# A change to a kernel

A Trainium2 kernel in raw Bass. Each change is traced through the code before it is run; then its result is given, and at the end why.

## The inputs

From the reference program:

~~~python
D_MODEL = 1024
BATCH = 1
SEQ = 256
DEPTH = 1
D_MIX = D_MODEL
D_ATT = D_MIX // 2
ATT_HEAD_DIM = 64
ATT_HEADS = D_ATT // ATT_HEAD_DIM
D_MLSTM = D_MIX - D_ATT
MLSTM_HEADS = 4
MLSTM_HEAD_DIM = D_MLSTM // MLSTM_HEADS
IN_WIDTH = 3 * D_ATT + 4 * D_MLSTM + 2 * MLSTM_HEADS
MOBA_BLOCK = 256
MOBA_TOPK = 3
MOBA_Q_CHUNK = 32
ROPE_THETA = 10000.0
MLSTM_CHUNK = 128
CONV_WIDTH = 4
N_GROUPS = 4
EXPERTS_PER_GROUP = 8
N_EXPERTS = N_GROUPS * EXPERTS_PER_GROUP
TOP_K_EXPERTS = 2
D_EXPERT = 512
MOE_BLOCK_ROWS = 256
NORM_EPS = 1e-6
NEG_INF = -1e30
DEPTH_2 = 2
N_MEM = 256
EPS = 1e-6
SEQ_WIDTH = 2 * D_MODEL
XA_HEADS = 4
XA_HEAD_DIM = D_MODEL // XA_HEADS
XA_WIDTH = XA_HEADS * XA_HEAD_DIM
MIX_WIDTH = SEQ_WIDTH + XA_WIDTH
GLA_HEADS = 4
GLA_DK = (D_MODEL // 2) // GLA_HEADS
GLA_DV = SEQ_WIDTH // GLA_HEADS
GLA_RANK = 16
GLA_TAU = 16.0
GLA_CHUNK = 64
S5_GROUP = 16
S5_GROUPS = SEQ_WIDTH // S5_GROUP
S5_STATE = 64
S5_CHUNK = 128
S5_DT_MIN = 1e-3
S5_DT_MAX = 1e-1
def setup_inputs(seed=0):
    out = dict(first_inputs(seed))
    for name, value in second_inputs(seed + 1).items():
        if name != "x":
            out[name + "_2"] = value
    return out
def setup_inputs(seed=0):
    import zlib
    import numpy as np
    out = dict(_drawn_inputs(seed))
    spreads = {}
    factors = {'norm1_g': 5.428,
     'conv_b': 8.0,
     'attn_out_g': 7.101,
     'mlstm_out_g': 8.0,
     'norm2_g': 3.912,
     'b_rg': 8.0,
     'b_re': 7.808,
     'norm_w_2': 3.109,
     'mem_norm_w_2': 8.0,
     'gla_gate_bias_2': 2.916,
     'gla_out_norm_w_2': 6.811,
     's5_lam_re_2': 200.0,
     's5_b_glu_2': 64.0,
     'final_norm_w_2': 22.489,
     's5_lam_im_2': 25.304,
     's5_log_step_2': 27.68,
     's5_b_re_2': 35.664,
     's5_b_im_2': 35.544,
     's5_c_re_2': 35.08,
     's5_c_im_2': 35.136}
    for name, (base, spread) in spreads.items():
        noise = np.random.default_rng([zlib.crc32(name.encode()), seed]).standard_normal(out[name].shape)
        drawn = base * np.exp(spread * noise) if base else spread * noise
        out[name] = jnp.asarray(drawn.astype(out[name].dtype))
    for name, factor in factors.items():
        out[name] = (out[name] * factor).astype(out[name].dtype)
    return out
~~~

## The kernel

This version passes the check below. Parts that the changes do not touch are left out, as marked.

~~~python
from contextlib import ExitStack
import numpy as np
import concourse.bass as bass
from concourse import mybir
F32 = mybir.dt.float32
I32 = mybir.dt.int32
U32 = mybir.dt.uint32
ALU = mybir.AluOpType
ACT = mybir.ActivationFunctionType
AX = mybir.AxisListType.X
P = 128
TOK = 256
TT = TOK // P
D = 1024
# ... lines 15 to 20 stand in the diff
TWO_PI = 2.0 * np.pi
TWO_PI_A = 6.28125
TWO_PI_B = float(np.float32(int((TWO_PI - TWO_PI_A) * 2 ** 21) / 2 ** 21))
TWO_PI_C = float(np.float32(TWO_PI - TWO_PI_A - TWO_PI_B))
ROUND = 12582912.0
N_ADA, N_IN, N_OUT, N_EXP = 12, 7, 2, 32
# ... lines 27 to 34 stand in the diff
T_S5_OUT = T_GLU + 8
# ... lines 36 to 44 stand in the diff
COLS = {}
_at = 0
for _name, _n in (("c", 8), ("b_ada", 32), ("norm1_g", 8), ("norm2_g", 8), ("conv_w", 32), ("conv_b", 8),
# ... lines 48 to 50 left out
N_COLS = _at
ROWS = {}
_at = 0
for _name, _n in (("b_g1", 1024), ("b_g2", 1024), ("attn_out_g", 512), ("mlstm_out_g", 512), ("norm_f_g", 1024),
                  ("b_router", 36), ("gla_bias", 512), ("gla_out_g", 512), ("final_norm", 1024)):
# ... lines 56 to 58 left out
class Core:
    def __init__(self, nc, ctx, dram):
        self.nc, self.ctx, self.dram = nc, ctx, dram
        self.ring = self.sb("ring", [P, RING, TILE])
        self.const = self.sb("const", [P, N_CONST])
        self.cols = self.sb("cols", [P, N_COLS])
        self.rows = self.sb("rows", [P, N_ROWS])
        self.x = self.sb("x", [P, TT, D])
        self.hT = self.sb("hT", [P, KD, TOK])
# ... lines 68 to 72 left out
        self.ps = ctx.enter_context(nc.psum_tensor("ps", [P, 8, 512], F32))
        self.stage_sems = None
        self.landed = [self.sem(f"weights_landed_{j}") for j in range(RING)]
        self.tile_done = self.sem("tile_done")
        self.stage_sems = []
    def sb(self, name, shape, dt=F32, ctx=None):
        return (ctx or self.ctx).enter_context(self.nc.sbuf_tensor(name, shape, dt))
    def sem(self, name):
        if self.stage_sems is None:
            return self.ctx.enter_context(self.nc.semaphore(name))
        self.stage_sems.append(self.nc.alloc_semaphore(name))
        return self.stage_sems[-1]
# ... lines 85 to 88 left out
    def c(self, name):
        a, b = CONSTS[name]
        return self.const[:, a:b]
# ... lines 92 to 99 left out
    def wait_tile(self, pe, n):
        pe.wait_ge(self.landed[n % RING], 16 * (n // RING + 1))
def bc(ap, axis, n):
    ap = ap.unsqueeze(axis)
    shape = list(ap.shape)
# ... lines 105 to 112 stand in the diff
    body = (n1 - n0) // RING
    if body > 1:
        with sp.Fori(0, body) as i:
            for j in range(RING):
                sp.wait_ge(k.tile_done, i * RING + (n0 + j - (RING - 1)))
                sp.dma_start(k.ring[:, (n0 + j) % RING, :],
                             k.dram["weights"][bass.ds(i * RING + (n0 + j), 1)].rearrange("a p n -> (a p) n")
                             ).then_inc(k.landed[(n0 + j) % RING], 16)
# ... lines 121 to 123 left out
def tm_tile(k, pe, n, lhs, out, k0=0):
# ... lines 125 to 127 left out
        for kk in range(KD):
            last = pe.matmul(out[:, t, :], lhs[:, k0 + kk, t * P:(t + 1) * P], w[:, kk, :],
                             start=(kk == 0), stop=(kk == KD - 1))
    last.then_inc(k.tile_done, 1)
def fm_tile(k, pe, n, rhs, out, k0=0):
# ... lines 133 to 135 left out
        for kk in range(KD):
            last = pe.matmul(out[:, f, :], w[:, kk, f * P:(f + 1) * P], rhs[:, k0 + kk, :],
                             start=(kk == 0), stop=(kk == KD - 1))
    last.then_inc(k.tile_done, 1)
# ... lines 140 to 144 left out
class NormT:
    def __init__(self, k, name, x, ctx, xn):
# ... lines 147 to 149 left out
        self.summed = k.sem(f"{name}_squares_summed")
        self.rstd_ready = k.sem(f"{name}_rstd_ready")
        self.scaled = k.sem(f"{name}_scaled")
        self.turned = k.sem(f"{name}_turned")
        self.done = k.sem(f"{name}_done")
    def act(self, act):
        for t in range(TT):
            act.activation(self.xn[:, t, :], self.x[:, t, :], ACT.Square,
                           accum_out=self.ss[:, t:t + 1]).then_inc(self.summed, 1)
    def pool(self, pool):
        pool.wait_ge(self.summed, TT)
        rsqrt_mean(self.k, pool, self.rstd[:], self.ss[:], D).then_inc(self.rstd_ready, 1)
# ... lines 162 to 169 left out
    def dve_out(self, dve, out, scale, shift=None):
        dve.wait_ge(self.turned, KD)
        src = self.k.ps[:, 0:4, :].rearrange("p b (f t) -> p (b f) t", f=2)
        for f in range(KD):
            dve.tensor_scalar(out[:, f, :], src[:, f, :], scale[:, f:f + 1],
                              None if shift is None else shift[:, f:f + 1], ALU.mult,
                              *(() if shift is None else (ALU.add,))).then_inc(self.done, 1)
# ... lines 177 to 180 left out
    return pool.tensor_tensor(out=out, in0=out, in1=k.c("minus_half")[:, 0:n], op=ALU.pow)
# ... lines 182 to 205 left out
def stage_modulation(k):
    nc, d = k.nc, k.dram
    with ExitStack() as ctx:
# ... lines 209 to 222 left out
        small_in, rows_in, x_in, mem_in, pos_in = (k.sem(s) for s in ("small_in", "rows_in", "x_in", "mem_in", "pos_in"))
        cexp_ready, csil_ready, row_out, angles_ready, tables_ready, cols_done = (
            k.sem(s) for s in ("cexp_ready", "csil_ready", "gate_rows_out", "angles_ready", "tables_ready", "cols_done"))
        mod_ps, row_ps = k.ps[:, 6, :], k.ps[:, 4:6, :]
        with nc.Block() as block:
            @block.sync
            def _(sp):
                sp.dma_start(k.cols[:], d["cols"]).then_inc(small_in, 16)
                sp.dma_start(k.const[:], d["consts"]).then_inc(small_in, 16)
                for n in range(RING):
                    sp.dma_start(k.ring[:, n, :], d["weights"][n]).then_inc(k.landed[n], 16)
                sp.dma_start(pos[:], d["positions"]).then_inc(pos_in, 16)
                sp.dma_start(mem[:], d["mem"]).then_inc(mem_in, 16)
                sp.dma_start(k.x[:], d["x"]).then_inc(x_in, 16)
                sp.dma_start(k.rows[:], d["rows"].partition_broadcast(P)).then_inc(rows_in, 16)
                stream(k, sp, T_ADA, T_ADA + N_ADA)
            @block.scalar
            def _(act):
                act.wait_ge(small_in, 32)
                act.activation(cexp[:], k.col("c", 0, KD), ACT.Exp, scale=-1.0).then_inc(cexp_ready, 1)
                act.wait_ge(mem_in, 16)
                norm_m.act(act)
                act.wait_ge(x_in, 16)
                norm_x.act(act)
                act.wait_ge(angles_ready, 2)
                act.activation(k.sin[:], red[:], ACT.Sin).then_inc(tables_ready, 1)
                act.activation(k.cos[:], redc[:], ACT.Sin).then_inc(tables_ready, 1)
            @block.gpsimd
            def _(pool):
                norm_m.pool(pool)
                norm_x.pool(pool)
            @block.vector
            def _(dve):
# ... lines 256 to 263 left out
                dve.sem_inc(row_out, 1)
# ... lines 265 to 268 left out
                    dve.tensor_scalar(ang[:, t, :], k.c("inv_freq"), posf[:, t:t + 1], None, ALU.mult)
# ... lines 270 to 276 left out
                for half, gate in enumerate(("b_g1", "b_g2")):
                    for j in range(2):
                        dve.wait_ge(k.tile_done, 6 * half + 5 + j)
# ... lines 280 to 321 left out
        def _(sp):
            sp.dma_start(a["w_gate"][:], k.dram["w_gate"]).then_inc(wg_in, 16)
            stream(k, sp, T_IN, T_IN + N_IN)
# ... lines 325 to 465 left out
def stage_conv(k, a):
    nc = k.nc
    with ExitStack() as ctx:
        acc = k.sb("conv_acc", [P, KD, TOK], ctx=ctx)
# ... lines 470 to 481 left out
            def _(pool):
                pool.memset(q4[:], 0.0).then_inc(arow, 1)
# ... lines 484 to 556 left out
            def _(pe):
                pe.wait_ge(m_ready, 1)
                pe.wait_ge(e_ready, 1)
                for t in range(TT):
                    last = pe.transpose(k.ps[:, t, 0:P], q4[:, t * P:(t + 1) * P], k.c("ident"))
                last.then_inc(quads_ready, 1)
def stage_mlstm(k, a):
    nc = k.nc
    with ExitStack() as ctx:
# ... lines 566 to 571 left out
        a_bc, masked, d_exp, s_raw, s_ready, kt, kw_ready, c_done, c_out, num0, num1, inter = (
            k.sem(s) for s in ("a_bc", "d_masked", "d_exp", "s_raw", "s_ready", "k_turned", "kw_ready", "c_done", "c_out",
# ... lines 574 to 579 left out
        acc = lambda i, h: k.ps[:, i + h // 2, 256 * (h % 2):256 * (h % 2) + 129]
# ... lines 581 to 609 left out
            def _(act):
                act.wait_ge(masked, 1)
                for h in range(4):
                    for t in range(TT):
                        s = slice(t * P, (t + 1) * P)
                        last = act.activation(dm[:, h, s], dm[:, h, s], ACT.Exp, bias=b_col(h, t))
                last.then_inc(d_exp, 1)
# ... lines 617 to 621 left out
                    last = dve.tensor_tensor(dm[:, :, s], abc[:, :, s], bc(k.c("causal_t"), 1, 4), ALU.add)
# ... lines 623 to 655 left out
def stage_out_projection(k, a):
    nc = k.nc
    with ExitStack() as ctx:
# ... lines 659 to 666 left out
        squares, rstd_ready, sig_exp, mix_ready, mix_turned, mixT_ready, x_ready, logits, router_in = (
            k.sem(s) for s in ("mix_squares", "head_rstd_ready", "sig_exp", "mix_ready", "mix_turned", "mixT_ready",
                               "x_ready", "logits_done", "router_in"))
        tps = k.ps[:, 0:4, :].rearrange("p b (f t) -> p (b f) t", f=2)
        groups = ((0, 512, 64, 0, 8, "attn_out_g"), (512, 1024, 128, 8, 12, "mlstm_out_g"))
        with nc.Block() as block:
# ... lines 673 to 679 stand in the diff
                act.wait_ge(x_ready, 1)
                norm.act(act)
            @block.gpsimd
# ... lines 683 to 688 left out
                    last = pool.tensor_tensor(out=rstd[:, t, :], in0=rstd[:, t, :], in1=k.c("minus_half")[:, 0:12],
                                              op=ALU.pow)
# ... lines 691 to 693 left out
            def _(dve):
# ... lines 695 to 717 left out
                for n in range(N_OUT):
                    dve.wait_ge(k.tile_done, T_OUT + n + 1)
# ... lines 720 to 728 left out
            def _(pe):
# ... lines 730 to 735 left out
                pe.wait_ge(norm.done, KD)
                pe.wait_ge(router_in, 16)
                for t in range(TT):
                    for kk in range(KD):
                        last = pe.matmul(k.ps[:, 4 + t, 0:36], k.hT[:, kk, t * P:(t + 1) * P], w_router[:, kk, :],
# ... lines 741 to 764 stand in the diff
                dve.drain()
                dve.tensor_copy(g8[:, :, 0:4], a["logits"][:, :, 0:4])
                dve.drain()
# ... lines 768 to 770 left out
                for t in range(TT):
                    dve.max_index(gi[:, t, :], gm[:, t, :], g8[:, t, :])
                    dve.tensor_scalar(ge[:, t, :], a["logits"][:, t, 0:4], gm[:, t, 0:1], None, ALU.subtract)
                dve.drain()
# ... lines 775 to 781 stand in the diff
                                      a["logits"][:, t, 4:36].rearrange("p (g e) -> p g e", g=4),
                                      bc(gmask[:, t, :], 2, 8), ALU.mult)
                dve.drain()
                dve.tensor_scalar(gmask[:], gmask[:], -NEG, NEG, ALU.mult, ALU.add)
# ... lines 786 to 790 left out
                for t in range(TT):
                    dve.max(et[:, t, :], em[:, t, :])
                dve.drain()
                for t in range(TT):
                    dve.max_index(ei[:, t, :], et[:, t, :], em[:, t, :])
# ... lines 796 to 801 stand in the diff
                dve.drain()
                dve.tensor_tensor(w1[:], w1[:], gs[:], ALU.mult)
                dve.drain()
                dve.reciprocal(w1[:], w1[:])
                dve.drain()
# ... lines 807 to 878 stand in the diff
        xn = k.sb("xn2", [P, TT, D], ctx=ctx)
        f = NormT(k, "norm_f", k.x, ctx, xn)
        g = NormT(k, "gla_norm", k.x, ctx, xn)
        x_ready, x_normed = k.sem("moe_added"), k.sem("x_normed")
        with nc.Block() as block:
            @block.vector
            def _(dve):
                dve.tensor_tensor(a["moe"][:], a["moe"][:], bc(k.row("b_g2"), 1, TT), ALU.mult)
                dve.drain()
                dve.tensor_tensor(k.x[:], k.x[:], a["moe"][:], ALU.add).then_inc(x_ready, 1)
# ... lines 889 to 897 left out
            def _(act):
                act.wait_ge(x_ready, 1)
                f.act(act)
                act.wait_ge(x_normed, 1)
                g.act(act)
            @block.gpsimd
            def _(pool):
                f.pool(pool)
                g.pool(pool)
            @block.tensor
            def _(pe):
                g.pe(pe)
def first_block(k):
    stage_modulation(k)
    with ExitStack() as ctx:
        a = {
# ... lines 914 to 918 left out
            "gate_rows": k.sb("gate_rows", [4, 2, TOK], ctx=ctx),
            "a_rows": k.sb("a_rows", [4, TOK], ctx=ctx),
            "gcol": k.sb("gcol", [P, TT, P], ctx=ctx),
# ... lines 922 to 933 stand in the diff
        stage_first_end(k, a)
def stage_tiles(k, name, first, specs, sp_extra=None, pe_extra=None, dve_extra=None):
    outs = {e: k.sem(f"{name}_out_{e}") for e in ("dve", "act")}
    nth = [sum(s[3] == spec[3] for s in specs[:m + 1]) for m, spec in enumerate(specs)]
    with k.nc.Block() as block:
        @block.sync
        def _(sp):
            if sp_extra:
                sp_extra(sp)
            stream(k, sp, first, first + len(specs))
        @block.tensor
        def _(pe):
            for m, (kind, src, k0, _engine, _write) in enumerate(specs):
                if m >= 3:
                    pe.wait_ge(outs[specs[m - 3][3]], nth[m - 3])
                if kind == "tm":
                    tm_tile(k, pe, first + m, src, pair(k, m), k0)
                else:
                    fm_tile(k, pe, first + m, src, pair_fm(k, m), k0)
            if pe_extra:
                pe_extra(pe)
        def write_out(engine, which):
            for m, (kind, _src, _k0, owner, write) in enumerate(specs):
                if owner == which:
                    engine.wait_ge(k.tile_done, first + m + 1)
                    write(engine, pair(k, m) if kind == "tm" else pair_fm(k, m)).then_inc(outs[which], 1)
        @block.vector
        def _(dve):
            write_out(dve, "dve")
            if dve_extra:
                dve_extra(dve)
        @block.scalar
        def _(act):
            write_out(act, "act")
# ... lines 968 to 976 left out
def stage_gla_gate(k, a):
    with ExitStack() as ctx:
# ... lines 979 to 983 left out
        r_done, rT_ready, g_pre, abs_ready, log_ready, g_ready, cum_done, exp_done, dec_ready, turned = (
            k.sem(s) for s in ("r_done", "rT_ready", "g_pre", "g_abs_ready", "g_log_ready", "g_ready", "cum_done",
                               "decay_exp_done", "decayed", "gla_turned"))
        q, key = a["qk"][:, :, 0:512], a["qk"][:, :, 512:1024]
        with k.nc.Block() as block:
# ... lines 989 to 1011 left out
            def _(act):
# ... lines 1013 to 1020 left out
                act.activation(a["decay"][:], k.ps[:, 6, 0:16], ACT.Exp).then_inc(exp_done, 1)
            @block.vector
            def _(dve):
# ... lines 1024 to 1035 left out
                dve.wait_ge(exp_done, 1)
# ... lines 1037 to 1043 left out
def stage_gla(k, a):
    HT = TOK // 2
    with ExitStack() as ctx:
# ... lines 1047 to 1049 left out
        att_done, att_ready, upd_done, state_ready, tile_out, o_ready, o_copied, summed, rstd_ready, o_normed, turned, gated = (
            k.sem(s) for s in ("att_done", "att_ready", "state_update_done", "state_ready", "o_tile_out", "o_ready",
# ... lines 1052 to 1055 left out
        with k.nc.Block() as block:
            @block.tensor
            def _(pe):
# ... lines 1059 to 1078 left out
                for t in range(TT):
# ... lines 1080 to 1090 left out
                    last.then_inc(o_ready, 1) if t else pe.sem_inc(o_ready, 1)
# ... lines 1092 to 1131 left out
            def _(act):
                act.wait_ge(tile_out, 1)
                act.wait_ge(o_copied, 1)
                for t in range(TT):
                    for h in range(4):
                        i = 4 * t + h
                        act.activation(junk[:], v[:, t, h * 512:(h + 1) * 512], ACT.Square,
                                       accum_out=ss[:, i:i + 1]).then_inc(summed, 1)
                        act.drain()
            @block.gpsimd
            def _(pool):
                pool.wait_ge(summed, 8)
                rsqrt_mean(k, pool, rstd[:], ss[:], 512).then_inc(rstd_ready, 1)
def stage_memory_attention(k, a, name):
    with ExitStack() as ctx:
# ... lines 1147 to 1150 left out
        scored, max_ready, exp_done, p_ready, turned, pT_ready, out_done = (
# ... lines 1152 to 1178 left out
            def _(act):
                act.wait_ge(max_ready, 1)
                for i in range(8):
                    last = act.activation(p[:, i, :], s_ps[:, i, :], ACT.Exp, bias=mx[:, i:i + 1], scale=1.0 / 16.0,
                                          accum_out=rs[:, i:i + 1])
                last.then_inc(exp_done, 1)
# ... lines 1185 to 1203 left out
def gla_layer(k):
    with ExitStack() as ctx:
        sb = lambda n, s: k.sb(n, s, ctx=ctx)
        a = {"zT": sb("gla_zT", [P, 24, TOK])}
        with ExitStack() as mid:
            sm = lambda n, s: k.sb(n, s, ctx=mid)
            a |= {"xqT": sm("gla_xqT", [P, 8, TOK]), "kmT": sm("gla_kmT", [P, 8, TOK]), "vm": sm("gla_vm", [P, TT, 1024])}
            with ExitStack() as inner:
# ... lines 1212 to 1215 left out
                def load(sp):
                    sp.dma_start(a["w_rank"][:], k.dram["w_rank"]).then_inc(low_in, 16)
                    sp.dma_start(a["w_up"][:], k.dram["w_up"]).then_inc(low_in, 16)
                    sp.wait_ge(low_in, 32)
# ... lines 1220 to 1241 left out
        def _(act):
            norm.act(act)
        @block.gpsimd
        def _(pool):
            norm.pool(pool)
        @block.vector
        def _(dve):
            norm.dve_scale(dve)
            norm.dve_out(dve, k.hT, gain)
        @block.tensor
        def _(pe):
            norm.pe(pe)
# ... lines 1254 to 1256 left out
        sb = lambda name, w: k.sb(name, [P, w], ctx=ctx)
# ... lines 1258 to 1265 left out
            def _(sp):
                for dst, name in ((lr, "lam_re_f"), (li, "lam_im_f"), (ls, "log_step_f"), (lrs, "lam_re_s"),
                                  (lis, "lam_im_s"), (lss, "log_step_s")):
                    sp.dma_start(dst[:], k.dram[name]).then_inc(lam_in, 16)
            @block.scalar
            def _(act):
                act.wait_ge(lam_in, 96)
                act.activation(dt[:], ls[:], ACT.Exp)
                act.activation(lss[:], lss[:], ACT.Exp).then_inc(dt_ready, 1)
                act.wait_ge(args_ready, 1)
                act.activation(mag[:], mag[:], ACT.Exp)
                act.activation(a["decay"][:], a["decay"][:], ACT.Exp)
                act.activation(s[:], th[:], ACT.Sin)
                act.activation(c[:], c[:], ACT.Sin).then_inc(trig_ready, 1)
# ... lines 1280 to 1316 left out
def stage_s5_scan(k, a):
    with ExitStack() as ctx:
        sb = lambda name, s: k.sb(name, s, ctx=ctx)
# ... lines 1320 to 1325 left out
        bb_ready, bu_done, u_staged, frac_ready, trig, x_ready, y_done, y_out = (
            k.sem(f"s5_{x}") for x in ("b_bar_ready", "bu_done", "u_staged", "frac_ready", "trig", "x_ready", "y_done", "y_out"))
        iota = bc(k.c("iota256"), 1, 4)
        with k.nc.Block() as block:
            @block.sync
            def _(sp):
                with sp.Fori(0, 8) as i:
                    for j in range(2):
                        f = i * 2 + j
                        sp.wait_ge(y_out, i * 2 + (1 + j))
                        sp.dma_start(braw[:, j], k.dram["s5_b"][bass.ds(f, 1)].rearrange("a p c s -> (a p) c s")).then_inc(bc_in[j], 16)
                        sp.dma_start(craw[:, j], k.dram["s5_c"][bass.ds(f, 1)].rearrange("a p q c h -> (a p) q c h")).then_inc(bc_in[j], 16)
# ... lines 1338 to 1358 left out
            def _(pe):
                with pe.Fori(0, 8) as i:
                    for j in range(2):
# ... lines 1362 to 1374 left out
                        last.then_inc(y_done, 1)
            @block.scalar
            def _(act):
                with act.Fori(0, 8) as i:
                    for j in range(2):
                        act.wait_ge(frac_ready, i * 2 + (1 + j))
                        act.activation(sin[:], frac[:], ACT.Sin, scale=6.2831845)
                        act.activation(cos[:], ang[:], ACT.Sin, scale=-6.2831845, bias=a["half_pi"][:]).then_inc(trig, 1)
            @block.vector
            def _(dve):
                dve.sem_inc(y_out, 2)
                with dve.Fori(0, 8) as i:
                    for j in range(2):
                        dve.tensor_tensor(ang[:], bc(a["turns"][:, bass.ds(i * 8 + 4 * j, 4)], 2, TOK), iota, ALU.mult)
                        dve.tensor_copy(a["u_stage"][:, j, :], a["uT"][:, bass.ds(i * 2 + j, 1), :].rearrange("p a t -> p (a t)")).then_inc(u_staged, 1)
# ... lines 1390 to 1421 left out
                        dve.wait_ge(y_done, i * 2 + (1 + j))
                        u = a["uT"][:, bass.ds(i * 2 + j, 1), :].rearrange("p a t -> p (a t)")
                        dve.scalar_tensor_tensor(out=u, in0=u, scalar=k.cols[:, bass.ds(i * 2 + (COLS["s5_d"][0] + j), 1)],
                                                 in1=k.ps[:, 4 + j, 0:TOK], op0=ALU.mult, op1=ALU.add).then_inc(y_out, 1)
def stage_glu_gate(k, a):
    sig_ready, gated = k.sem("sig_ready"), k.sem("y_gated")
    with k.nc.Block() as block:
        @block.scalar
        def _(act):
            for f in range(16):
                act.activation(a["glu"][:, f, :], a["glu"][:, f, :], ACT.Sigmoid, bias=k.col("s5_b_glu", f)).then_inc(sig_ready, 1)
        @block.vector
        def _(dve):
            z = a["zT"][:, 0:16, :]
            dve.tensor_tensor(z, z, a["uT"][:], ALU.mult)
            dve.wait_ge(sig_ready, 16)
            dve.drain()
            dve.tensor_tensor(z, z, a["glu"][:], ALU.mult)
# ... lines 1440 to 1442 left out
        def _(act):
            act.activation(a["uT"][:], a["uT"][:], ACT.Gelu_apprx_tanh)
# ... lines 1445 to 1457 left out
                def _(dve):
                    dve.memset(a["half_pi"][:], float(np.pi / 2))
# ... lines 1460 to 1487 left out
            def _(act):
                norm.act(act)
            @block.gpsimd
            def _(pool):
                norm.pool(pool)
            @block.vector
            def _(dve):
                dve.wait_ge(norm.rstd_ready, 1)
                for t in range(TT):
                    dve.scalar_tensor_tensor(out=k.x[:, t, :], in0=k.x[:, t, :], scalar=norm.rstd[:, t:t + 1],
                                             in1=k.row("final_norm"), op0=ALU.mult, op1=ALU.mult)
# ... lines 1499 to 1507 left out
def store(k, out):
    stored = k.sem("stored")
    with k.nc.Block() as block:
        @block.sync
        def _(sp):
            sp.dma_start(out.rearrange("a (t p) d -> p (a t) d", p=P), k.x[:]).then_inc(stored, 16)
            sp.wait_ge(stored, 16)
def constants():
    c = np.zeros((P, N_CONST), np.float32)
    p = np.arange(P)
    def put(name, value):
        a, b = CONSTS[name]
        c[:, a:b] = np.asarray(value, np.float32).reshape(P, -1)
    put("ident", np.eye(P))
    q = p[:, None, None] + P * np.arange(TT)[None, :, None]
# ... lines 1523 to 1529 stand in the diff
    put("one_hot4", hot)
    same = p[:, None] // 64 == p[None, :] // 64
    put("chunk_tri", same & (p[:, None] <= p[None, :]))
    put("chunk_suffix", same & (p[:, None] > p[None, :]))
# ... lines 1534 to 1539 stand in the diff
    def feature(v):
        v = v.reshape(16, 8, 1, -1)
        return np.broadcast_to(v, (16, 8, 16, v.shape[-1])).transpose(1, 2, 0, 3).reshape(P, -1)
# ... lines 1543 to 1558 left out
def kernel(**inputs):
# ... lines 1560 to 1562 left out
    def wide(w, rows=1024, width=512):
# ... lines 1564 to 1570 left out
    groups = [
        ada, wide(w_in[:, :3584]), wide(g["w_out"][0]),
        np.stack([g["w1"][0].reshape(N_EXP, KD, P, 512).transpose(0, 2, 1, 3).reshape(N_EXP, P, TILE),
                  g["w3"][0].reshape(N_EXP, KD, P, 512).transpose(0, 2, 1, 3).reshape(N_EXP, P, TILE),
                  g["w2"][0].reshape(N_EXP, 4, P, 1024).transpose(0, 2, 1, 3).reshape(N_EXP, P, TILE)],
                 axis=1).reshape(3 * N_EXP, P, TILE),
# ... lines 1577 to 1582 stand in the diff
        return v.reshape(n, P).T
    cols = np.zeros((P, N_COLS), np.float32)
    def put_col(name, value):
# ... lines 1586 to 1596 left out
    put_col("s5_d", by_feature(g["s5_d_2"][0], 16))
    put_col("s5_b_glu", by_feature(g["s5_b_glu_2"][0], 16))
    put_col("b_gate", g["b_gate"][0].reshape(2, 4).T)
# ... lines 1600 to 1606 stand in the diff
        "w_router": np.concatenate([g["w_rg"][0], g["w_re"][0]], axis=1).reshape(KD, P, 36).transpose(1, 0, 2),
        "w_rank": gla[:, 3072:3088].reshape(KD, P, 16).transpose(1, 0, 2), "w_up": g["gla_w_gate_up_2"][0],
        **s5_arrays(g),
    }
    nc = bacc.Bacc("TRN2", target_bir_lowering=False, num_devices=1)
    fed, dram = {}, {}
    for name, value in arrays.items():
        fed[f"in_{name}"] = np.ascontiguousarray(value)
        dram[name] = nc.dram_tensor(f"in_{name}", value.shape, mybir.dt.from_np(value.dtype), kind="ExternalInput").ap()
# ... lines 1616 to 1618 left out
~~~

## The check

Each version is built for the chip and then run in the instruction-level simulator with its race detector on. The run must end, and the outputs must be finite and agree with the reference within bounds. A version can fail by a data race, a semaphore race, a deadlock, NaN or inf, wrong values, a read of memory that it has not written, or a refusal by the build. The simulator fills memory that was never written with NaN and refuses most reads of bytes that still belong to an earlier tile.

## Change 1, to the kernel above

~~~diff
--- before.py
+++ after.py
@@ -15,6 +15,7 @@
 KD = D // P
 EPS = 1e-6
 NEG = -1e30
+SLOTS = 64
 RING = 3
 TILE = 4096
 PI = 3.1415925
@@ -27,8 +28,7 @@
 T_ADA = 0
 T_IN = T_ADA + N_ADA
 T_OUT = T_IN + N_IN
-T_MOE = T_OUT + N_OUT
-T_GLA = T_MOE + 3 * N_EXP
+T_GLA = T_OUT + N_OUT
 T_GLA_OUT = T_GLA + 18
 T_S5 = T_GLA_OUT + 6
 T_GLU = T_S5 + 16
@@ -36,9 +36,10 @@
 T_END = T_S5_OUT + 6
 CONSTS = {}
 _at = 0
-for _name, _n in (("ident", 128), ("causal", 512), ("causal_t", 128), ("inv_freq", 32), ("iota32", 32),
+for _name, _n in (("ident", 128), ("causal", 512), ("causal_t", 128), ("inv_freq", 32), ("iota64", 64),
                   ("one_hot4", 512), ("chunk_tri", 128), ("chunk_suffix", 128), ("chunk_ind", 2),
-                  ("iota256", 256), ("minus_half", 16)):
+                  ("iota256", 256), ("minus_half", 16),
+                  ("before", 128), ("ones", 128), ("slot_limits", 3)):
     CONSTS[_name] = (_at, _at + _n)
     _at += _n
 N_CONST = _at
@@ -105,8 +106,9 @@
     shape[axis] = n
     return ap.broadcast_to(shape)
 def stream(k, sp, used_from, used_to):
-    n0, n1 = max(used_from, 1) + RING - 1 if used_from else RING, min(used_to + RING, T_END)
-    n0 = used_from + RING
+    n0, n1 = used_from + RING, min(used_to + RING, T_END)
+    if used_to < T_GLA:
+        n1 = min(n1, T_GLA)
     def load(n, j):
         sp.wait_ge(k.tile_done, n - (RING - 1))
         sp.dma_start(k.ring[:, j, :], k.dram["weights"][n]).then_inc(k.landed[j], 16)
@@ -673,7 +675,9 @@
             @block.sync
             def _(sp):
                 sp.dma_start(w_router[:], k.dram["w_router"]).then_inc(router_in, 16)
-                stream(k, sp, T_OUT, T_OUT + N_OUT)
+                for j in range(RING):
+                    sp.wait_ge(k.tile_done, T_GLA - RING + j + 1)
+                    sp.dma_start(k.ring[:, j, :], k.dram["experts"][j]).then_inc(a["expert_landed"][j], 16)
             @block.scalar
             def _(act):
                 act.activation(sig[:], a["o_m"][:], ACT.Exp, scale=-1.0).then_inc(sig_exp, 1)
@@ -741,24 +745,31 @@
                                          start=(kk == 0), stop=(kk == KD - 1))
                 last.then_inc(logits, 1)
 def stage_route(k, a):
-    nc = k.nc
     with ExitStack() as ctx:
-        g8 = k.sb("g8", [P, TT, 8], ctx=ctx)
-        gm = k.sb("g_top", [P, TT, 8], ctx=ctx)
-        gi = k.sb("g_idx", [P, TT, 8], U32, ctx=ctx)
-        gf = k.sb("g_idx_f", [P, TT, 8], ctx=ctx)
-        ge = k.sb("g_exp", [P, TT, 4], ctx=ctx)
-        gs = k.sb("g_sum", [P, TT], ctx=ctx)
-        gmask = k.sb("g_mask", [P, TT, 4], ctx=ctx)
-        em = k.sb("e_masked", [P, TT, 32], ctx=ctx)
-        et = k.sb("e_top", [P, TT, 8], ctx=ctx)
-        ei = k.sb("e_idx", [P, TT, 8], U32, ctx=ctx)
-        ef = k.sb("e_idx_f", [P, TT, 8], ctx=ctx)
-        dl = k.sb("e_gap", [P, TT], ctx=ctx)
-        w1 = k.sb("w_first", [P, TT], ctx=ctx)
-        w2 = k.sb("w_second", [P, TT], ctx=ctx)
-        gap_ready, exp_done = k.sem("gap_ready"), k.sem("route_exp_done")
-        with nc.Block() as block:
+        sb = lambda name, s, dt=F32: k.sb(name, s, dt, ctx=ctx)
+        g8, gm, gi, gf = sb("g8", [P, TT, 8]), sb("g_top", [P, TT, 8]), sb("g_idx", [P, TT, 8], U32), sb("g_idx_f", [P, TT, 8])
+        ge, gs, gmask = sb("g_exp", [P, TT, 4]), sb("g_sum", [P, TT]), sb("g_mask", [P, TT, 4])
+        em, et = sb("e_masked", [P, TT, 32]), sb("e_top", [P, TT, 8])
+        ei, ef = sb("e_idx", [P, TT, 8], U32), sb("e_idx_f", [P, TT, 8])
+        dl, w1, w2 = sb("e_gap", [P, TT]), sb("w_first", [P, TT]), sb("w_second", [P, TT])
+        is1, is2, chosen = sb("is_first", [P, TT, 32]), sb("is_second", [P, TT, 32]), sb("chosen", [P, TT, 32])
+        over, most = sb("over", [P, 3]), sb("most", [P, 1])
+        gap_ready, exp_done, chosen_ready, ranked, h_turned = (
+            k.sem(s) for s in ("gap_ready", "route_exp_done", "chosen_ready", "ranked", "h_turned_back"))
+        with k.nc.Block() as block:
+            @block.tensor
+            def _(pe):
+                for t in range(TT):
+                    for f in range(KD):
+                        last = pe.transpose(k.ps[:, 2 * t + f // 4, (f % 4) * P:(f % 4 + 1) * P],
+                                            k.hT[:, f, t * P:(t + 1) * P], k.c("ident"))
+                last.then_inc(h_turned, 1)
+                pe.wait_ge(chosen_ready, 1)
+                pe.matmul(k.ps[:, 4, 0:32], k.c("before"), chosen[:, 0, :], start=True, stop=True)
+                pe.matmul(k.ps[:, 4, 32:64], k.c("before"), chosen[:, 1, :], start=True, stop=False)
+                pe.matmul(k.ps[:, 4, 32:64], k.c("ones"), chosen[:, 0, :], start=False, stop=True)
+                pe.matmul(k.ps[:, 5, 0:32], k.c("ones"), chosen[:, 0, :], start=True, stop=False)
+                pe.matmul(k.ps[:, 5, 0:32], k.c("ones"), chosen[:, 1, :], start=False, stop=True).then_inc(ranked, 1)
             @block.vector
             def _(dve):
                 dve.memset(g8[:], -3e38)
@@ -775,7 +786,7 @@
                 dve.tensor_copy(gf[:], gi[:])
                 dve.drain()
                 for t in range(TT):
-                    dve.tensor_scalar(gmask[:, t, :], k.c("iota32")[:, 0:4], gf[:, t, 0:1], None, ALU.is_equal)
+                    dve.tensor_scalar(gmask[:, t, :], k.c("iota64")[:, 0:4], gf[:, t, 0:1], None, ALU.is_equal)
                 dve.drain()
                 for t in range(TT):
                     dve.tensor_tensor(em[:, t, :].rearrange("p (g e) -> p g e", g=4),
@@ -796,6 +807,12 @@
                 dve.tensor_tensor(dl[:], et[:, :, 1], et[:, :, 0], ALU.subtract).then_inc(gap_ready, 1)
                 dve.drain()
                 dve.tensor_copy(ef[:], ei[:])
+                dve.drain()
+                for t in range(TT):
+                    dve.tensor_scalar(is1[:, t, :], k.c("iota64")[:, 0:32], ef[:, t, 0:1], None, ALU.is_equal)
+                    dve.tensor_scalar(is2[:, t, :], k.c("iota64")[:, 0:32], ef[:, t, 1:2], None, ALU.is_equal)
+                dve.drain()
+                dve.tensor_tensor(chosen[:], is1[:], is2[:], ALU.add).then_inc(chosen_ready, 1)
                 dve.wait_ge(exp_done, 1)
                 dve.tensor_reduce(gs[:], ge[:], AX, ALU.add)
                 dve.tensor_scalar(w1[:], dl[:], 1.0, None, ALU.add)
@@ -807,72 +824,179 @@
                 dve.tensor_tensor(w2[:], w1[:], dl[:], ALU.mult)
                 dve.drain()
                 for t in range(TT):
-                    dve.tensor_scalar(a["comb"][:, t, :], k.c("iota32"), ef[:, t, 0:1], w1[:, t:t + 1], ALU.is_equal, ALU.mult)
-                    dve.tensor_scalar(em[:, t, :], k.c("iota32"), ef[:, t, 1:2], w2[:, t:t + 1], ALU.is_equal, ALU.mult)
-                dve.drain()
-                dve.tensor_tensor(a["comb"][:], a["comb"][:], em[:], ALU.add)
-                dve.memset(a["moe"][:], 0.0)
+                    dve.tensor_scalar(is1[:, t, :], is1[:, t, :], w1[:, t:t + 1], None, ALU.mult)
+                    dve.tensor_scalar(is2[:, t, :], is2[:, t, :], w2[:, t:t + 1], None, ALU.mult)
+                dve.drain()
+                dve.tensor_tensor(a["comb"][:, :, 0:N_EXP], is1[:], is2[:], ALU.add)
+                dve.wait_ge(ranked, 1)
+                r = a["rank"][:, :, 0:N_EXP]
+                dve.scalar_tensor_tensor(out=r, in0=k.ps[:, 4, 0:64].rearrange("p (t e) -> p t e", t=TT), scalar=1.0,
+                                         in1=chosen[:], op0=ALU.add, op1=ALU.mult)
+                dve.tensor_reduce(most[:], k.ps[:, 5, 0:32], AX, ALU.max)
+                dve.drain()
+                dve.tensor_scalar(r, r, -1.0, None, ALU.add)
+                dve.tensor_tensor(over[:], most[:].broadcast_to([P, 3]), k.c("slot_limits"), ALU.is_gt)
+                dve.drain()
+                dve.tensor_scalar(a["rank"][:, :, N_EXP:N_EXP + 1], a["rank"][:, :, 0:1], -float(SLOTS), None, ALU.add)
+                dve.tensor_copy(a["comb"][:, :, N_EXP:N_EXP + 1], a["comb"][:, :, 0:1])
+                dve.tensor_reduce(most[:], over[:], AX, ALU.add)
+                dve.drain()
+                dve.tensor_scalar(a["passes"][:], most[:], 1.0, None, ALU.add)
             @block.scalar
             def _(act):
                 act.wait_ge(gap_ready, 1)
                 act.activation(ge[:], ge[:], ACT.Exp)
                 act.activation(dl[:], dl[:], ACT.Exp).then_inc(exp_done, 1)
+                act.wait_ge(h_turned, 1)
+                act.copy(a["h2"][:], k.ps[:, 0:4, :].rearrange("p (t b) c -> p t (b c)", t=TT))
 def stage_experts(k, a):
-    nc = k.nc
     with ExitStack() as ctx:
-        gate = k.sb("gate", [P, 4, TOK], ctx=ctx)
-        act_t = k.sb("act_t", [P, 4, TOK], ctx=ctx)
-        silu_done, a_ready, y_done, y_out = (k.sem(s) for s in ("silu_done", "act_ready", "y_done", "y_out"))
-        h1, h3 = (k.ps[:, 2 * i:2 * i + 2, :].rearrange("p b (f t) -> p (b f) t", f=2) for i in range(2))
-        y = k.ps[:, 4:8, :].rearrange("p (n t) c -> p n t c", n=2)
-        t0 = T_MOE // RING
-        with nc.Block() as block:
+        sb = lambda name, s: k.sb(name, s, ctx=ctx)
+        sel, selw = sb("sel", [P, TT, SLOTS]), sb("sel_weighted", [P, TT, P])
+        selT = sb("selT", [SLOTS, 2, TOK])
+        xg = sb("x_gathered", [P, KD, SLOTS])
+        gate, act_t = sb("gate", [P, 4, SLOTS]), sb("act_t", [P, 4, SLOTS])
+        y = sb("y_slots", [SLOTS, D])
+        names = ("sel_ready", "xg_done", "xg_ready", "silu_done", "act_ready", "selT_done", "selT_ready", "scattered",
+                 "y_ready", "moe_zeroed", "moe_summed")
+        sel_ready, xg_done, xg_ready, silu_done, act_ready, selT_done, selT_ready, scattered, y_ready, zeroed, summed = (
+            k.sem(n) for n in names)
+        done, landed = a["expert_tile_done"], a["expert_landed"]
+        acc = k.ps[:, 0:4, :].rearrange("p (t n) c -> p t n c", t=TT)
+        xg_ps = k.ps[:, 4, :].rearrange("p (f s) -> p f s", f=KD)
+        h1, h3 = (k.ps[:, 5, 256 * i:256 * i + 256].rearrange("p (f s) -> p f s", f=4) for i in range(2))
+        selT_ps = k.ps[:, 5, 0:TOK]
+        y_ps = k.ps[0:SLOTS, 6:8, :]
+        def passes(eng):
+            return eng.value_load(a["passes"][0:1, 0:1], min_val=1, max_val=TOK // SLOTS)
+        with k.nc.Block() as block:
             @block.sync
             def _(sp):
-                stream(k, sp, T_MOE, T_GLA)
+                n_pass = passes(sp)
+                def load(step, e):
+                    for j in range(RING):
+                        sp.wait_ge(done, step * 3 + j)
+                        sp.dma_start(k.ring[:, j, :],
+                                     k.dram["experts"][bass.ds(e * 3 + j, 1)].rearrange("a p n -> (a p) n")
+                                     ).then_inc(landed[j], 16)
+                with sp.Fori(0, n_pass) as p:
+                    with sp.Fori(1, N_EXP) as e:
+                        load(p * N_EXP + e, e)
+                    with sp.If(p < n_pass - 1):
+                        for j in range(RING):
+                            sp.wait_ge(done, p * (3 * N_EXP) + (3 * N_EXP + j))
+                            sp.dma_start(k.ring[:, j, :], k.dram["experts"][j]).then_inc(landed[j], 16)
+                for j in range(RING):
+                    sp.wait_ge(done, n_pass * (3 * N_EXP) + j)
+                    sp.dma_start(k.ring[:, j, :], k.dram["weights"][T_GLA + j]).then_inc(k.landed[j], 16)
             @block.tensor
             def _(pe):
-                with pe.Fori(0, N_EXP) as e:
-                    for j, out in ((0, h1), (1, h3)):
-                        pe.wait_ge(k.landed[j], e * 16 + 16 * (t0 + 1))
-                        pe.wait_ge(a_ready, e + 1)
-                        w = k.ring[:, j, :].rearrange("p (k n) -> p k n", k=KD)
-                        for f in range(4):
-                            for kk in range(KD):
-                                last = pe.matmul(out[:, f, :], w[:, kk, f * P:(f + 1) * P], k.hT[:, kk, :],
-                                                 start=(kk == 0), stop=(kk == KD - 1))
-                        last.then_inc(k.tile_done, 1)
-                    pe.wait_ge(k.landed[2], e * 16 + 16 * (t0 + 1))
-                    pe.wait_ge(a_ready, e + 2)
-                    pe.wait_ge(y_out, e + 1)
-                    w = k.ring[:, 2, :].rearrange("p (k n) -> p k n", k=4)
-                    for n in range(2):
+                n_pass = passes(pe)
+                def gather():
+                    for f in range(KD):
                         for t in range(TT):
-                            for f in range(4):
-                                last = pe.matmul(y[:, n, t, :], act_t[:, f, t * P:(t + 1) * P], w[:, f, n * 512:(n + 1) * 512],
-                                                 start=(f == 0), stop=(f == 3))
-                    last.then_inc(k.tile_done, 1)
+                            last = pe.matmul(xg_ps[:, f, :], a["h2"][:, t, f * P:(f + 1) * P], sel[:, t, :],
+                                             start=(t == 0), stop=(t == TT - 1))
+                    last.then_inc(xg_done, 1)
+                def turn_selection():
+                    for t in range(TT):
+                        last = pe.transpose(selT_ps[:, t * P:(t + 1) * P], selw[:, t, :], k.c("ident"))
+                    last.then_inc(selT_done, 1)
+                def scatter(b, start=False, stop=False):
+                    for t in range(TT):
+                        for n in range(2):
+                            last = pe.matmul(acc[:, t, n, :], selT[:, b, t * P:(t + 1) * P], y[:, n * 512:(n + 1) * 512],
+                                             start=start, stop=stop, skip_group_check=True)
+                    return last
+                pe.wait_ge(zeroed, 1)
+                pe.sem_inc(done, 2)
+                scatter(1, start=True)
+                pe.wait_ge(sel_ready, 1)
+                gather()
+                turn_selection()
+                with pe.Fori(0, n_pass) as p:
+                    with pe.Fori(0, N_EXP // 2) as i:
+                        for b in range(2):
+                            s = p * N_EXP + i * 2 + b
+                            pe.wait_ge(xg_ready, s + 1)
+                            pe.wait_ge(selT_ready, s + 1)
+                            for j, out in ((0, h1), (1, h3)):
+                                pe.wait_ge(landed[j], s * 16 + 16)
+                                w = k.ring[:, j, :].rearrange("p (k n) -> p k n", k=KD)
+                                for f in range(4):
+                                    for kk in range(KD):
+                                        last = pe.matmul(out[:, f, :], w[:, kk, f * P:(f + 1) * P], xg[:, kk, :],
+                                                         start=(kk == 0), stop=(kk == KD - 1))
+                                last.then_inc(done, 1)
+                            pe.wait_ge(sel_ready, s + 2)
+                            gather()
+                            pe.wait_ge(y_ready, s + 1)
+                            scatter(1 - b).then_inc(scattered, 1)
+                            pe.wait_ge(act_ready, s + 2)
+                            turn_selection()
+                            pe.wait_ge(landed[2], s * 16 + 16)
+                            w = k.ring[:, 2, :].rearrange("p (k n) -> p k n", k=4)
+                            for n in range(2):
+                                for f in range(4):
+                                    last = pe.matmul(y_ps[:, n, :], act_t[:, f, :], w[:, f, n * 512:(n + 1) * 512],
+                                                     start=(f == 0), stop=(f == 3))
+                            last.then_inc(done, 1)
+                pe.wait_ge(y_ready, n_pass * N_EXP + 1)
+                scatter(1, stop=True).then_inc(summed, 1)
             @block.scalar
             def _(act):
-                with act.Fori(0, N_EXP) as e:
-                    act.wait_ge(k.tile_done, e * 3 + T_MOE + 1)
-                    act.wait_ge(a_ready, e + 1)
-                    act.activation(gate[:], h1, ACT.Silu).then_inc(silu_done, 1)
+                n_pass = passes(act)
+                act.wait_ge(zeroed, 1)
+                act.wait_ge(selT_done, 1)
+                act.copy(selT[:, 0, :], selT_ps[0:SLOTS, :]).then_inc(selT_ready, 1)
+                with act.Fori(0, n_pass) as p:
+                    with act.Fori(0, N_EXP // 2) as i:
+                        for b in range(2):
+                            s = p * N_EXP + i * 2 + b
+                            act.wait_ge(done, s * 3 + 3)
+                            act.wait_ge(act_ready, s + 1)
+                            act.activation(gate[:], h1, ACT.Silu).then_inc(silu_done, 1)
+                            act.wait_ge(scattered, s + 1)
+                            act.wait_ge(selT_done, s + 2)
+                            act.copy(selT[:, 1 - b, :], selT_ps[0:SLOTS, :]).then_inc(selT_ready, 1)
+                            act.wait_ge(done, s * 3 + 5)
+                            act.copy(y[:].rearrange("p (n c) -> p n c", n=2), y_ps[:]).then_inc(y_ready, 1)
             @block.vector
             def _(dve):
-                dve.sem_inc(a_ready, 1)
-                dve.sem_inc(y_out, 1)
-                with dve.Fori(0, N_EXP) as e:
-                    dve.wait_ge(silu_done, e + 1)
-                    dve.wait_ge(k.tile_done, e * 3 + T_MOE + 2)
-                    dve.tensor_tensor(act_t[:], gate[:], h3, ALU.mult).then_inc(a_ready, 1)
-                    dve.wait_ge(k.tile_done, e * 3 + T_MOE + 3)
+                n_pass = passes(dve)
+                def select(e):
                     for t in range(TT):
-                        for n in range(2):
-                            o = a["moe"][:, t, n * 512:(n + 1) * 512]
-                            last = dve.scalar_tensor_tensor(out=o, in0=y[:, n, t, :], in1=o, op0=ALU.mult, op1=ALU.add,
-                                                            scalar=a["comb"][:, t, bass.ds(e, 1)])
-                    last.then_inc(y_out, 1)
+                        r = a["rank"][:, t, e]
+                        dve.tensor_scalar(sel[:, t, :], k.c("iota64"), r, None, ALU.is_equal)
+                        last = dve.tensor_scalar(selw[:, t, 0:SLOTS], k.c("iota64"), r, a["comb"][:, t, e], ALU.is_equal, ALU.mult)
+                    return last
+                dve.memset(y[:], 0.0)
+                dve.memset(selT[:], 0.0)
+                dve.memset(selw[:], 0.0)
+                dve.drain()
+                dve.sem_inc(zeroed, 1)
+                dve.sem_inc(y_ready, 1)
+                dve.sem_inc(act_ready, 1)
+                select(slice(0, 1)).then_inc(sel_ready, 1)
+                dve.wait_ge(xg_done, 1)
+                dve.tensor_copy(xg[:], xg_ps[:]).then_inc(xg_ready, 1)
+                with dve.Fori(0, n_pass) as p:
+                    with dve.Fori(0, N_EXP // 2) as i:
+                        for b in range(2):
+                            s = p * N_EXP + i * 2 + b
+                            dve.wait_ge(xg_done, s + 1)
+                            dve.wait_ge(selT_done, s + 1)
+                            select(bass.ds(i * 2 + (b + 1), 1)).then_inc(sel_ready, 1)
+                            dve.wait_ge(silu_done, s + 1)
+                            dve.wait_ge(done, s * 3 + 4)
+                            dve.tensor_tensor(act_t[:], gate[:], h3, ALU.mult).then_inc(act_ready, 1)
+                            dve.wait_ge(xg_done, s + 2)
+                            dve.tensor_copy(xg[:], xg_ps[:]).then_inc(xg_ready, 1)
+                    dve.drain()
+                    dve.tensor_scalar(a["rank"][:], a["rank"][:], -float(SLOTS), None, ALU.add)
+                    dve.drain()
+                dve.wait_ge(summed, 1)
+                dve.tensor_copy(a["moe"][:].rearrange("p t (n c) -> p t n c", n=2), acc[:])
 def stage_first_end(k, a):
     nc = k.nc
     with ExitStack() as ctx:
@@ -922,12 +1046,17 @@
             "mix": k.sb("mix", [P, TT, D], ctx=ctx),
             "logits": k.sb("logits", [P, TT, 36], ctx=ctx),
         }
+        a["expert_landed"] = [k.sem(f"expert_landed_{j}") for j in range(RING)]
+        a["expert_tile_done"] = k.sem("expert_tile_done")
         stage_in_projection(k, a)
         stage_attention(k, a)
         stage_conv(k, a)
         stage_mlstm(k, a)
         stage_out_projection(k, a)
-        a["comb"] = k.sb("comb", [P, TT, 32], ctx=ctx)
+        a["comb"] = k.sb("comb", [P, TT, N_EXP + 1], ctx=ctx)
+        a["rank"] = k.sb("rank", [P, TT, N_EXP + 1], ctx=ctx)
+        a["passes"] = k.sb("passes", [P, 1], I32, ctx=ctx)
+        a["h2"] = k.sb("h2", [P, TT, D], ctx=ctx)
         a["moe"] = k.sb("moe", [P, TT, D], ctx=ctx)
         stage_route(k, a)
         stage_experts(k, a)
@@ -1523,7 +1652,7 @@
     put("causal", np.where(np.arange(TOK)[None, None, :] <= q, 0.0, NEG))
     put("causal_t", np.where(p[:, None] <= p[None, :], 0.0, NEG))
     put("inv_freq", np.tile(np.float32(10000.0) ** (-np.arange(32, dtype=np.float32) / np.float32(32)), (P, 1)))
-    put("iota32", np.tile(np.arange(32), (P, 1)))
+    put("iota64", np.tile(np.arange(64), (P, 1)))
     hot = np.zeros((P, 4, P))
     for h in range(4):
         hot[h, h] = 1.0
@@ -1534,6 +1663,9 @@
     put("chunk_ind", p[:, None] // 64 == np.arange(2)[None, :])
     put("iota256", np.tile(np.arange(TOK), (P, 1)))
     put("minus_half", np.full((P, 16), -0.5))
+    put("before", p[:, None] < p[None, :])
+    put("ones", np.ones((P, P)))
+    put("slot_limits", np.tile(SLOTS * np.arange(1, 4), (P, 1)))
     return c
 def s5_arrays(g):
     lam_re, lam_im, step = g["s5_lam_re_2"][0], g["s5_lam_im_2"][0], g["s5_log_step_2"][0]
@@ -1577,6 +1709,7 @@
         wide(gla[:, :3072]), wide(gla[:, 3088:]), kv[0], wide(g["w_out_2"][0]),
         wide(g["s5_w_in_2"][0]), kv[1], wide(g["s5_w_glu_2"][0]), wide(g["w_out_2"][1]),
     ]
+    experts = groups.pop(3)
     weights = np.concatenate(groups, axis=0)
     assert weights.shape[0] == T_END
     def by_feature(v, n):
@@ -1600,7 +1733,7 @@
     rows = np.concatenate([b_ada[2], b_ada[5], g["attn_out_g"][0], g["mlstm_out_g"][0], g["norm_f_g"], g["b_rg"][0],
                            g["b_re"][0], g["gla_gate_bias_2"][0], g["gla_out_norm_w_2"][0], g["final_norm_w_2"]])
     arrays = {
-        "weights": weights, "cols": cols, "rows": rows, "consts": constants(),
+        "weights": weights, "experts": experts, "cols": cols, "rows": rows, "consts": constants(),
         "positions": g["positions"].reshape(TT, P).T,
         "x": g["x"].reshape(TT, P, D).transpose(1, 0, 2), "mem": g["mem_2"].reshape(TT, P, D).transpose(1, 0, 2),
         "w_gate": w_in[:, 3584:].reshape(KD, P, 8).transpose(1, 0, 2),
~~~

### Trace

1. Hunks in order.
- `SLOTS = 64`; `T_GLA = T_OUT + N_OUT` = 12+7+2 = 21; consts gain `iota64`, `before`, `ones`, `slot_limits`.
- `stream`: `n1` is capped at 21 while `used_to < T_GLA`.
- `stage_out_projection`: SP loads `experts[0..2]` into `ring`, incrementing `expert_landed[j]`.
- `stage_route`: PE transposes into banks 0-3, count matmuls into banks 4 and 5; DVE builds `is1`, `is2`, `chosen`, `comb`, `rank`, `passes`; ACT copies `h2`.
- `stage_experts`: rewritten. `acc` banks 0-3, `xg_ps` bank 4, `h1`/`h3`/`selT_ps` bank 5, `y_ps` banks 6-7; eleven semaphores plus `done`, `landed`.
- `first_block`: new semaphores and buffers. Host: new constants, `experts` split from `weights`.

2. Weight ring. `stream(T_IN=12, 19)`: n0 = 15, n1 = min(22, 21) = 21, so tiles 15..20 load and tile 21 does not. The out-projection loads wait `tile_done >= 19, 20, 21` for slots 0, 1, 2, whose last tiles are 18, 19, 20 (18 % 3 = 0); each count marks that tile's last matmul. The removed `stream(T_OUT…)` took only waits for tiles 22, 23 with it. `k.landed[j]` stands at 7·16 = 112; GLA tile 21 waits 16·(7+1) = 128, supplied by the tail loads of `stage_experts`. `tile_done` stays 21 and the first GLA write-out waits 22. The counts agree.

3. `stage_route`, PSUM. Bank 4: three matmuls; the second `start=True` clears the bank's bits, but columns 0:32 are a finished group and keep their data, and the third matmul adds onto 32:64, whose bits the second set. DVE reads banks 4 and 5 behind `dve.wait_ge(ranked, 1)`. ACT reads banks 0-3 behind `h_turned`; transposes land at bank 2t + f//4, matching `"p (t b) c -> p t (b c)"`. `scalar_tensor_tensor` has one PSUM input. Do the in-place scalings of `is1`, `is2` overtake the read that forms `chosen`? Several `dve.drain()` lie between. Is column `N_EXP` of `rank` read before it is written? It is written from `rank[:, :, 0:1]` after a drain, and read only in the next stage. `passes` = 1 + number of limits exceeded, 1..4.

4. SP against `done`. PE adds 2 first, then per step s: w1 gives 3s+3, w3 3s+4, w2 3s+5. Loading step s slot j waits 3s+j, which equals the value after step s−1 finished slot j: 3(s−1)+3+j. For s = 1: 3, 4, 5. For the wrap at p = 0: 96, 97, 98 = step 32. The tail with n_pass = 1: 96, 97, 98, last value 3·31+5 = 98. Reachable. `landed[j] >= 16s+16`: one DMA per step per slot, each on its own semaphore, the next issued only after consumption.

5. Does `pe.sem_inc(done, 2)` collide with matmul increments? It precedes them on PE's queue and is executed by the sequencer; the lowest wait on `done` is 3, which needs it and the w1 matmul of step 0 both. `zeroed`, `y_ready`, `act_ready` get their seed after `dve.drain()`, which covers the three memsets.

6. Bank 5, the shared one. Prologue: `turn_selection` writes columns 0:256, ACT copies to `selT[:, 0]` behind `selT_done >= 1`. Step s: PE writes `h1` behind `selT_ready >= s+1` (ACT's copy done). `h1` finishes, `done` = 3s+3, and ACT runs `act.activation(gate[:], h1, ACT.Silu)` behind `act.wait_ge(done, s * 3 + 3)` and `act_ready >= s+1`. PE goes on to j = 1 with only `pe.wait_ge(landed[1], s * 16 + 16)` and writes `h3` = `k.ps[:, 5, 256:512]`. So ACT reads bank 5 columns 0:256 while PE writes bank 5 columns 256:512, all four quadrants. Does any line order them? PE waits on no `silu_done`; ACT waits 3s+3, not 3s+4; `silu_done` is waited only by DVE. At s = 0 the three tiles were prefetched a stage earlier, so `landed[1] >= 16` holds already and the 32 `h3` matmuls follow at once. The Trainium skill, PSUM — Partial Sum Buffer, states that a TensorE write and a ScalarE read in one bank × quadrant collide even at disjoint columns, and that the guard has to be by bank. The earlier version held `h1` in banks 0-1 and `h3` in banks 2-3 with the same wait pattern, which the new layout loses. This is an unordered same-bank pair at every step.

7. Rest of bank 5. DVE reads `h3` behind `silu_done >= s+1` and `done >= 3s+4`, after both. `turn_selection` waits `act_ready >= s+2`, the DVE multiply, itself after the Silu. The next step's `h1` waits `selT_ready >= s+2`. Those three pairs are ordered.

8. Bank 4 and `xg`. In-loop `gather` for s+1 overwrites `xg_ps` after `xg_ready >= s+1`. DVE's copy into `xg` waits `xg_done >= s+2`, raised by a matmul issued after the `h1`/`h3` reads of `xg`; the Trainium skill, TensorE: Matmul & The Clock Gate, states matmuls start and end in program order. `select` rewrites `sel`, `selw` behind `xg_done >= s+1` and `selT_done >= s+1`, the last readers.

9. `y`, `y_ps`, `selT`. Scatter of step s−1 uses `selT[:, 1-b]` behind `y_ready >= s+1`; at s = 0 both operands are the zero memsets. ACT overwrites `selT[:, 1-b]` and `y` behind `scattered >= s+1`. PE rewrites `y_ps` after `y_ready >= s+1`. The final scatter uses b = 1 (s = 31), waiting `y_ready >= 33` = 1 + 32. `selT[:, 1]` was filled at s = 30 and s = 31 wrote half 0. ACT's `y_ps` read overlaps PE work in banks 4 and 5 only. `act_t` is rewritten at s+1 behind `done >= 3(s+1)+4`, past its w2 readers.

10. Values across passes. At i = 15, b = 1, `select` takes column 32 = rank of expert 0 minus 64; the end-of-pass subtraction shifts all 33 columns behind a drain. Unchosen tokens hold −1 and match no slot. In the last pass the extra selection matches nothing used. `acc` opens with `start=True` once per bank and accumulates over all 128 partitions.

11. Deadlock check at s = 0: DVE select needs `xg_done`, `selT_done` = 1 (prologue); PE needs `xg_ready`, `selT_ready` = 1; ACT's wait on `selT_done >= 2` comes after Silu, which frees DVE, which frees PE's transpose. No cycle. SBUF growth is about 8 KiB for `h2` plus small tiles; the total cannot be formed from the printed lines. How the builder treats `value_load` and register loop bounds, the Trainium skill does not say.

12. Weighing. Counts, ring reuse and values close. One fault stays open: step 6, ACT's Silu read of `h1` against PE's `h3` writes in bank 5, with no semaphore between them on any schedule, first at s = 0. The bytes are disjoint, so detection depends on a check by bank; the check lists bank conflicts among data races. The forecast is a failure by data race.

Verdict before the run: it fails with a data race (chance of passing: 22 in 100).

### Result

The version failed with a data race.

~~~text
PsumBankConflict: PSUM bank conflict (core 0): Activation READ(ps) and the earlier PE WRITE(ps) both use PSUM bank 5, partitions 0-31, and nothing orders them: the earlier instruction is PE instruction #767 and engine Activation is only synchronized with PE instructions through #757.
Prior Instruction I-1714 :  PE Matmult out=[dt.float32@ps_set+2880:[[4096, 128], [1, 64]]] in=[dt.float32@x_gathered_set+64:[[512, 128], [1, 64]], dt.float32@ring_set+4736:[[12288, 128], [1, 128]]] start_tensor_calc=False stop_tensor_calc=False tile_size=(128, 128) tile_position=(0, 0) 
Current Instruction I-1932 : ACT Activation wait:S[act_ready]>=R[Activation_tmp_1929] out=[dt.float32@gate_set:[[256, 128], [1, 256]]] in=[dt.float32@ps_set+2560:[[4096, 128], [1, 256]], 0, 1, 0] func=ActivationFunctionType.Silu  update:S[silu_done]++1
~~~

## Trying a fix

Step 6 found this. PE's write at `ps_set+2880` is column 320 of bank 5, inside `h3`; ACT's Silu reads `h1` from 2560. ACT, synchronized with PE through #757, must be ordered after #767: its wait has to count `h3`'s increment too.

~~~diff
--- before.py
+++ after.py
@@ -954,5 +954,5 @@
                         for b in range(2):
                             s = p * N_EXP + i * 2 + b
-                            act.wait_ge(done, s * 3 + 3)
+                            act.wait_ge(done, s * 3 + 4)
                             act.wait_ge(act_ready, s + 1)
                             act.activation(gate[:], h1, ACT.Silu).then_inc(silu_done, 1)
~~~

`done` reaches 3s+4 only with the last `h3` matmul, so Silu follows both halves. PE's next bank 5 write is `turn_selection`, behind `act_ready >= s+2`, which follows Silu through `silu_done`. No cycle arises: `h3` needs only `landed[1]` and what `h1` waited for. The other bank pairs look ordered. The risk left is a fault that the first one hid, in the register loops, the handover of `ring`, or the values. Chance of passing: 80 in 100.

The patched version passed the check.

The run confirms that waiting for 3s+4 removes the conflict and brings no deadlock or wrong values under this check; the patched version was not run on a chip. The patch cures the fault. It gives up the overlap of Silu with the `h3` matmuls, which a shared bank forbids. Making PE wait `silu_done >= s + 1` before its j = 1 matmuls would order the pair too, and is untested.

## Why change 1 failed

The deciding rule is in the message and in the Trainium skill, PSUM — Partial Sum Buffer: two engines that use one bank × quadrant must be ordered, even at disjoint columns. Before the change the early wait was safe because `h1` lay in banks 0-1 and `h3` in banks 2-3. By that page, overlapping accesses on a chip would raise `PSUM_COLLISION`, and the reader would mostly get wrong data (not run).

The trace in hindsight. The forecast was right, and step 6 decided it. Step 12 is wrong on one point: the printed check names a data race but does not list bank conflicts among data races; the result shows that it counts them so. Step 2's "only waits" is too narrow: the removed call also issued the loads of tiles 22 and 23. Step 6 says that the tiles of s = 0 were prefetched a stage earlier, so that `landed[1] >= 16` holds already. `stage_out_projection` issues those loads two stages earlier, with `stage_route` between, and no printed line shows that they have landed by then. The race needs only that PE's `landed[1]` wait does not wait for Silu and that ACT's wait for 3s+3 does not cover the `h3` matmuls. None of these slips changes the forecast. Recounted, the `done` values 3s+3, 3s+4, 3s+5, the tail waits 96 to 98 for one pass and `y_ready >= 33` all hold. Step 2 took tile 21's wait and each tile's `tile_done` count from helpers partly left out. Step 11 left the SBUF total and `value_load` open; the patched version's pass shows that the build accepts the space and the register loop bounds.

To carry over. When a change moves two matmul outputs from separate PSUM banks into one bank, recheck each reader's wait: unless PE itself waits for the reader, it must cover the last PE write to that bank × quadrant that can come before the read is done, not only the write of its own columns.
